# Retuned load splits for the tail tiles and the last tile of a row-wise max-abs kernel

A Trainium2 kernel in Tile, reviewed for correctness before it was run.

## The reference

~~~python
import numpy as np
def setup_inputs():
    rows = 8192
    cols = 8192
    return {
        "x": np.random.randn(rows, cols).astype(np.float32),
    }
def reference(
    x: np.ndarray,
) -> np.ndarray:
    return np.linalg.norm(x, ord=np.inf, axis=1)
import numpy as _np_drawn
_drawn = setup_inputs
def setup_inputs():
    _np_drawn.random.seed(21931611)
    return _drawn()
~~~

## The kernel before

This version passed the check below.

~~~python
import copy
import logging
logging.getLogger("concourse").setLevel(logging.ERROR)
from contextlib import ExitStack
import concourse.bass as bass
import concourse.tile as tile
from concourse import bass_utils, mybir
from concourse._compat import with_exitstack
F32 = mybir.dt.float32
X = mybir.AxisListType.X
TAIL = [
    [12672, 3712],
    [4992, 11392],
    [7040, 9344],
    [9344, 7040],
    [3584, 6784, 6016],
    [3968, 4224, 4736, 3456],
    [4096, 3584, 3200, 2944, 2560],
]
LAST = (
    [(0, w) for w in (2176, 1792, 1792, 1664)]
    + [(1, w) for w in (1664, 1408, 1280, 1152, 1024, 896)]
    + [(0, 768), (1, 768)]
)
HEAD, STEP = 32, 8
def segments(loads, cols):
    out, at = [], 0
    for i, w in enumerate(loads):
        end = at + w
        while at < end:
            r = at // cols
            to = min(end, (r + 1) * cols)
            out.append((i, r, at - r * cols, to - at))
            at = to
    return out
def start_first_load_early(nc):
    sp = mybir.EngineType.SP
    first, *rest = nc.main_func.blocks
    for block in rest:
        insts = block.instructions
        for i, ins in enumerate(insts):
            if ins.engine == sp and type(ins).__name__ == "InstDMACopy":
                assert not ins.sync_info.on_wait
                moved = insts[i]
                block.instructions = insts[:i] + insts[i + 1 :]
                head = first.instructions
                at = next(k for k, h in enumerate(head) if h.engine == sp)
                first.instructions = head[:at] + [moved] + head[at:]
                return
def clear_range(nc, clear, first, last):
    instr = list(clear.instr)
    assert instr[13:15] == [clear.ant_dict["range_first"], clear.ant_dict["range_last"]]
    instr[13:15] = [first, last]
    return mybir.InstISA(
        isa_opcode=clear.isa_opcode,
        instr=instr,
        op_name=clear.op_name,
        ant_dict=clear.ant_dict | {"range_first": first, "range_last": last},
        ant_isa_is_sequencer_only=clear.ant_isa_is_sequencer_only,
        verify=clear.verify,
        name=nc.get_next_instruction_name(),
        engine=clear.engine,
        ins=[],
        outs=[],
    )
def finish_on_pool(nc):
    sp, pool = mybir.EngineType.SP, mybir.EngineType.Pool
    body, end = nc.main_func.blocks[-2:]
    last_store = [
        i
        for i in body.instructions
        if i.engine == sp and type(i).__name__ == "InstDMACopy"
    ][-1]
    lane = last_store.sync_info.on_update[0].id
    insts = end.instructions
    src = next(i for i in insts if i.engine == sp)
    assert type(src).__name__ == "InstDrain" and not src.sync_info.on_update
    at = next(k for k, i in enumerate(insts) if type(i).__name__ == "InstISA")
    drain, clear = insts[at - 1], insts[at]
    assert drain.engine == clear.engine == pool
    assert type(drain).__name__ == "InstDrain"
    assert not (drain.sync_info and drain.sync_info.on_wait)
    met = {}
    for i in body.instructions:
        for s in i.sync_info.on_wait if i.sync_info else []:
            met[s.id] = max(met.get(s.id, 0), s.wait_value)
    waits = [s for s in src.sync_info.on_wait if met.get(s.id, 0) < s.wait_value]
    last = [s for s in waits if s.id == lane]
    others = [s for s in waits if s.id != lane]
    assert len(last) == 1 and clear.ant_dict["mode"] == 1
    def wait(waits, updates):
        return mybir.InstEventSemaphore(
            name=nc.get_next_instruction_name(),
            engine=pool,
            ins=[],
            outs=[],
            sync_info=mybir.SyncInfo(on_wait=waits, on_update=updates),
        )
    lo, hi = clear.ant_dict["range_first"], clear.ant_dict["range_last"]
    tail = [wait([s], []) for s in others]
    for a, b in ((lo, lane - 1), (lane + 1, hi)):
        if a <= b:
            tail.append(clear_range(nc, clear, a, b))
    reset = mybir.SyncUpdate(
        sync_type="semaphore",
        id=lane,
        ant_name=last[0].ant_name,
        update_mode="sem-sub-imm",
        update_value=last[0].wait_value,
    )
    tail.append(wait(last, [reset]))
    end.instructions = [i for i in insts[: at - 1] if i.name != src.name] + tail
def rewait(i, waits):
    return copy.replace(
        i,
        sync_info=mybir.SyncInfo(
            on_wait=waits, on_update=list(i.sync_info.on_update)
        ),
    )
def drop_implied_waits(nc):
    sp, dve = mybir.EngineType.SP, mybir.EngineType.DVE
    body = nc.main_func.blocks[-2]
    insts = list(body.instructions)
    counter, seen, upto = None, {}, []
    for i in insts:
        if i.engine != dve or i.sync_info is None:
            continue
        for s in i.sync_info.on_wait:
            assert s.sync_type == "semaphore" and s.wait_mode == "sem-ge-imm"
            seen[s.id] = max(seen.get(s.id, 0), s.wait_value)
        for s in i.sync_info.on_update:
            assert s.update_mode in ("sem-inc", "sem-add-imm")
            assert counter in (None, s.id)
            counter = s.id
            upto += [dict(seen)] * s.update_value
    behind, total = {}, {}
    for n, i in enumerate(insts):
        if i.sync_info is None:
            continue
        waits = i.sync_info.on_wait
        own = max([s.wait_value for s in waits if s.id == counter], default=0)
        if type(i).__name__ == "InstDMACopy":
            (up,) = i.sync_info.on_update
            total[up.id] = total.get(up.id, 0) + up.update_value
            behind[up.id, total[up.id]] = own
            if i.engine == sp and own and len(waits) > 1:
                known = upto[own - 1]
                insts[n] = rewait(
                    i,
                    [
                        s
                        for s in waits
                        if s.id == counter or s.wait_value > known.get(s.id, 0)
                    ],
                )
        elif i.engine == dve and own and len(waits) > 1:
            past = max(behind.get((s.id, s.wait_value), 0) for s in waits)
            if past >= own:
                insts[n] = rewait(i, [s for s in waits if s.id != counter])
    body.instructions = insts
def clear_partials_early(nc):
    pool = mybir.EngineType.Pool
    main, (*_, body, end) = nc.main_func.blocks[0], nc.main_func.blocks
    (clear,) = [i for i in body.instructions if type(i).__name__ == "InstMemset"]
    assert clear.engine == pool and not clear.sync_info.on_wait
    (up,) = clear.sync_info.on_update
    for block in (body, end):
        block.instructions = [
            i
            if i.sync_info is None or all(s.id != up.id for s in i.sync_info.on_wait)
            else rewait(i, [s for s in i.sync_info.on_wait if s.id != up.id])
            for i in block.instructions
            if i.name != clear.name
        ]
    clear = copy.replace(clear, sync_info=mybir.SyncInfo(on_wait=[], on_update=[]))
    head = list(main.instructions)
    at = next(
        k
        for k, i in enumerate(head)
        if i.engine == pool and type(i).__name__ == "InstDrain"
    )
    main.instructions = head[:at] + [clear] + head[at:]
def open_without_vector(nc):
    dve, pool = mybir.EngineType.DVE, mybir.EngineType.Pool
    main = nc.main_func.blocks[0]
    out = []
    for i in main.instructions:
        kind = type(i).__name__
        if i.engine == dve and kind in ("InstDrain", "InstEventSemaphore"):
            continue
        if i.engine == pool and kind == "InstEventSemaphore":
            waits = [
                copy.replace(s, wait_value=s.wait_value - 1)
                for s in i.sync_info.on_wait
            ]
            updates = [
                copy.replace(s, update_value=s.update_value - 1)
                for s in i.sync_info.on_update
            ]
            assert all(s.update_value == 3 for s in updates)
            i = copy.replace(
                i, sync_info=mybir.SyncInfo(on_wait=waits, on_update=updates)
            )
        out.append(i)
    main.instructions = out
@with_exitstack
def kernel_body(
    ctx: ExitStack,
    tc: tile.TileContext,
    x: bass.AP,
    out: bass.AP,
    G: int = 6,
    B: int = 2,
    BUFS: int = 3,
    PAD: int = 256,
    LINE: int = 128,
):
    nc = tc.nc
    P = nc.NUM_PARTITIONS
    rows, cols = x.shape
    W = B * cols
    n_tail = B * (len(TAIL) + 1)
    n_bulk_rows = rows // P - n_tail
    assert n_bulk_rows % (G * B) == 0
    A = n_bulk_rows // (G * B)
    split = n_bulk_rows * P
    x_b = x[:split].rearrange("(a p n b) c -> a n p (b c)", p=P, a=A, n=G, b=B)
    out_b = out[:split].rearrange("(a p n b) -> p a (n b)", p=P, a=A, n=G, b=B)
    x_t = x[split:].rearrange("(p t b) c -> t p (b c)", p=P, b=B)
    out_t = out[split:].rearrange("(p t) -> p t", p=P)
    outp = ctx.enter_context(tc.tile_pool(name="outp", bufs=1))
    sbuf = ctx.enter_context(tc.tile_pool(name="sbuf", bufs=BUFS))
    segs = [segments(loads, cols) for loads in TAIL]
    k_max = max(sum(r == b for _, r, _, _ in s) for s in segs for b in range(B))
    parts_of = [sum(r == b for r, _ in LAST) - 1 for b in range(B)]
    assert sum(parts_of) <= PAD
    r_bulk = outp.tile([P, A, G * B], F32)
    r_tail = outp.tile([P, n_tail], F32)
    part = outp.tile([P, n_tail - B, k_max], F32)
    used = [HEAD, A * G * B, n_tail, (n_tail - B) * k_max]
    gap = -sum(-(-n // STEP) * STEP for n in used) % LINE
    outp.tile([P, gap], F32, name="gap")
    nc.gpsimd.memset(part[:], 0.0)
    def absmax(o, i):
        return nc.vector.reduce_max(
            out=o, in_=i, axis=X, apply_absolute_value=True
        )
    for a in range(A):
        for n in range(G):
            t = sbuf.tile([P, W + PAD], F32, tag="t")
            nc.sync.dma_start(out=t[:, :W], in_=x_b[a, n])
            absmax(
                r_bulk[:, a, n * B : (n + 1) * B],
                t[:, :W].rearrange("p (b c) -> p b c", b=B),
            )
    for i, loads in enumerate(TAIL):
        t = sbuf.tile([P, W + PAD], F32, tag="t")
        todo = segs[i]
        seen = [0] * B
        at = 0
        for j, w in enumerate(loads):
            nc.sync.dma_start(out=t[:, at : at + w], in_=x_t[i][:, at : at + w])
            at += w
            for _, b, c, n in [s for s in todo if s[0] == j]:
                k, lo = seen[b], b * cols + c
                absmax(part[:, i * B + b, k : k + 1], t[:, lo : lo + n])
                seen[b] += 1
    def after(ins, first, kind):
        info = mybir.DependencyInfo(kind, mybir.DependencyReason.SCHED_ONLY)
        tc.add_manual_dep(ins.ins, first.ins.name, info, reason="order")
    t = sbuf.tile([P, W + PAD], F32, tag="t")
    left = parts_of[:]
    col = [0] * B
    at, slot = 0, {}
    ends = [w for _, w in LAST[-B:]]
    lo = W - sum(ends)
    for b in range(B):
        slot[b] = -(-lo // LINE) * LINE + ends[b]
        lo = slot[b] + parts_of[b]
    assert lo <= W + PAD
    for j, (b, w) in enumerate(LAST):
        final = left[b] == 0
        to = slot[b] - w if final else at
        frm = b * cols + col[b]
        nc.sync.dma_start(out=t[:, to : to + w], in_=x_t[len(TAIL)][:, frm : frm + w])
        col[b] += w
        if final:
            r = n_tail - B + b
            absmax(r_tail[:, r : r + 1], t[:, to : slot[b] + parts_of[b]])
        else:
            left[b] -= 1
            k = slot[b] + left[b]
            done = absmax(t[:, k : k + 1], t[:, to : to + w])
            at += w
        if j == 0:
            ins = absmax(r_tail[:, : n_tail - B], part[:])
            after(ins, done, mybir.DependencyClass.NoSync)
        if j == len(LAST) - 3:
            ins = nc.scalar.dma_start(out=out_b, in_=r_bulk[:])
            after(ins, done, mybir.DependencyClass.Sync)
    nc.sync.dma_start(out=out_t, in_=r_tail[:])
    nc.at_finalize(clear_partials_early)
    nc.at_finalize(drop_implied_waits)
    nc.at_finalize(start_first_load_early)
    nc.at_finalize(finish_on_pool)
    nc.at_finalize(open_without_vector)
_INS = ['x']
_OUTS = [((8192,), 'float32')]
def kernel(**inputs):
    import numpy as _np
    import concourse.bacc as _bacc
    import concourse.tile as _tile
    from concourse import mybir as _mybir
    from concourse.bass_utils import run_bass_kernel_spmd as _run
    nc = _bacc.Bacc("TRN2", target_bir_lowering=False, num_devices=1)
    arrays, args = {}, []
    for name in _INS:
        a = _np.ascontiguousarray(inputs[name])
        if a.dtype.kind in "iu":
            a = a.astype(_np.int64)
        arrays[f"in_{name}_dram"] = a
        args.append(nc.dram_tensor(f"in_{name}_dram", a.shape, _mybir.dt.from_np(a.dtype), kind="ExternalInput").ap())
    for i, (shape, dtype) in enumerate(_OUTS):
        dt = _mybir.dt.from_np(_np.dtype(dtype))
        args.append(nc.dram_tensor(f"out_{i}_dram", shape, dt, kind="ExternalOutput").ap())
    with _tile.TileContext(nc) as tc:
        kernel_body(tc, *args)
    r = _run(nc, [arrays], core_ids=[0])
    got = tuple(r.results[0][f"out_{i}_dram"] for i in range(len(_OUTS)))
    return got[0]
~~~

## The change

The kernel computes the largest absolute value of each row of an 8192 by 8192 fp32 matrix, with loads on the SP queue and reductions on the Vector engine. The change picks new chunk widths for six of the seven tail tiles and cuts the last tile into ten loads instead of twelve. The last tile's chunks now mostly alternate between its two rows, and both rows end on 1024-column chunks. The aim is to keep the Vector engine closer behind the DMA stream and shorten the work after the last byte lands.

~~~diff
--- before.py
+++ after.py
@@ -8,20 +8,19 @@
 from concourse._compat import with_exitstack
 F32 = mybir.dt.float32
 X = mybir.AxisListType.X
 TAIL = [
-    [12672, 3712],
-    [4992, 11392],
-    [7040, 9344],
+    [11904, 4480],
     [9344, 7040],
-    [3584, 6784, 6016],
-    [3968, 4224, 4736, 3456],
-    [4096, 3584, 3200, 2944, 2560],
+    [6400, 9984],
+    [9344, 7040],
+    [6016, 3456, 6912],
+    [6144, 5376, 4864],
+    [4352, 3840, 3456, 2432, 2304],
 ]
 LAST = (
-    [(0, w) for w in (2176, 1792, 1792, 1664)]
-    + [(1, w) for w in (1664, 1408, 1280, 1152, 1024, 896)]
-    + [(0, 768), (1, 768)]
+    [(0, 2432), (1, 2304), (0, 2048), (1, 1920), (1, 1664), (0, 1536)]
+    + [(1, 1280), (0, 1152), (0, 1024), (1, 1024)]
 )
 HEAD, STEP = 32, 8
 def segments(loads, cols):
     out, at = [], 0
~~~

## The check

The check is the build for the chip, then a run in the instruction-level simulator with its race detector on. The run must end, and the outputs must be finite and agree with the reference within bounds. The ways it can end:

A. it passes
B. a data race: two accesses to the same memory (SBUF, PSUM or DRAM) that nothing orders, a PSUM bank conflict among them
C. a semaphore race: a wait that different increments can meet, or an increment or clear that is not ordered with a wait and can change what the wait sees
D. deadlock or hang: instructions wait on each other for ever, whether the build finds the cycle, the simulator stops, or the run times out
E. NaN or inf turns up in an output or on the way
F. wrong values: finite, but they differ from the reference by more than the check allows
G. a read of memory that was never written or still holds another tile's data, or an access out of bounds
H. the build refuses the kernel: no space, an operand or instruction that the hardware rules do not allow, or a check of the builder such as low-precision accumulation
I. the chip stops the program with an error

## The review, before the run

Only `TAIL` and `LAST` change, so the review asks whether every quantity derived from them still holds, including the finalize hooks that edit semaphores.

**Coverage.** Every new `TAIL` row sums to W = 16384; for example 6016+3456+6912 and 4352+3840+3456+2432+2304. In `LAST`, row 0 is 2432+2048+1536+1152+1024 = 8192 and row 1 is 2304+1920+1664+1280+1024 = 8192. `len(TAIL)` stays 7, so `n_tail` = 16, there are 48 bulk rows per partition, and A = 4.

**`part`.** The largest segment count for one row is 3, from row 1 of the last tail entry. Its first two loads end exactly at 8192, and `segments` handles that without an empty piece. `k_max` stays 3, and `gap` stays 112. Unwritten cells hold the memset's 0.0, which is neutral for a maximum of absolute values.

**Last tile layout.** `parts_of` = [4, 4] and `ends` = [1024, 1024]. `lo` starts at 14336, already a multiple of 128, so `slot[0]` = 15360. Then 15364 rounds up to 15488 and `slot[1]` = 16512. The final `lo` is 16516, under 16640.
- Non-final chunks fill 0..14336.
- Row 0's final chunk fills 14336..15360, with partials in 15360..15363.
- Row 1's final chunk fills 15488..16512, with partials in 16512..16515.
- Nothing overlaps, and each final `absmax` reads only written columns.

`LAST[-B:]` is still row 0 then row 1, which `ends[b]` needs. Each row's fifth chunk is the one that finds `left[b] == 0`.

**`done`.** At `j == len(LAST) - 3` = 7 the chunk is (0, 1152). It is not final, so `done` is that trip's own instruction. At j = 0 it is also set.

**Vector read-after-write.** Row 0's final reduce now directly follows the partial from j = 7 that it reads. The Trainium skill's page "VectorE: DVE Perf Modes" says program order does not make this safe. Tile emits a wait on the Vector counter. `drop_implied_waits` removes it only if the awaited load itself waited for that count. The load at j = 8 has no such Vector wait, so the wait stays. Row 1's final reduce needs only j = 6, which is covered by the wait before it.

At j = 0 the slot-release wait can be dropped. The first load of that tile carries the same Vector count, so order is kept through the DMA.

**DMA lanes.** The skill's page "DMA: Bandwidth & Descriptors" warns against two DMAs in flight on one semaphore. Assume eight lanes used in turn. The first `LAST` load is number 43 and its lane was last used by load 35, the first load of `TAIL[5]`. The Vector count it waits for only covers `TAIL[4]`, so `s.wait_value > known.get(s.id, 0)` keeps the lane wait. The old split was alike: load 44 against load 36, also in `TAIL[5]`. `TAIL[6]`'s first load has six loads in the two tiles before it, so its lane wait is implied. Later loads in a tile have no Vector wait and are not edited.

**End of kernel.** There are 55 HWDGE DMAs instead of 58, so the last store moves to another lane. `finish_on_pool` reads that lane from the instruction, takes the amount to subtract from its wait, and guards empty clear ranges with `if a <= b`. Load lanes are met by Vector waits. The ACT store sits within three DMAs of the end, so it shares no lane with the last store; its wait lands in `others` before the clears.

**Slots.** There are still 32 tiles of tag `t` over three buffers in the same order. No hook adds a wait that could close a cycle. Early memset, first load and opening barrier are untouched: the first write to `part` still follows load 24, issued after that barrier.

**Numerics.** A maximum of fp32 absolute values is exact under any split.

The place deserving least trust is `drop_implied_waits` with `finish_on_pool`, because lane numbers shift. Both derive their values from the instructions.

Chances: A 94%, B 1.5%, C 1.5%, D 0.5%, E 0.3%, F 0.7%, G 0.5%, H 0.8%, I 0.2%.

Forecast: A.

## The result

The version passed the check.

## An earlier try

An earlier version of this change was refused by the build:

~~~text
AssertionError: tensor_tensor on nc.gpsimd: max with in0 dt.float32, in1 dt.float32 and out dt.float32 has no Pool-engine datapath: with a floating-point out the Pool engine runs only pow, or add, subtract and mult on floating-point inputs (neuron-cc: NCC_IBIR766 "the Pool engine only supports pow/add/subtract/mult for float TensorTensor", or NCC_IXCG966 / NCC_IXCG083 when in0 is a 32- or 64-bit integer); use nc.vector.tensor_tensor
  line 403, in kernel: kernel_body(tc, *args)
  line 330, in kernel_body: n = halve(t, help_at, h)
  line 277, in halve: nc.gpsimd.tensor_tensor(
~~~

From that version to this one:

~~~diff
--- before.py
+++ after.py
@@ -8,18 +8,19 @@
 from concourse._compat import with_exitstack
 F32 = mybir.dt.float32
 X = mybir.AxisListType.X
-WHOLE = 5
-SHARED = [
-    [(8960, 0, 6144, 2), (7424, 0, 0, 0)],
-    [(7808, 0, 3072, 3), (5632, 1, 2048, 3), (2944, 0, 0, 0)],
+TAIL = [
+    [11904, 4480],
+    [9344, 7040],
+    [6400, 9984],
+    [9344, 7040],
+    [6016, 3456, 6912],
+    [6144, 5376, 4864],
+    [4352, 3840, 3456, 2432, 2304],
 ]
 LAST = (
-    [(0, 2944, 0, 0), (0, 2944, 1536, 4), (0, 1664, 0, 0)]
-    + [(1, w, 0, 0) for w in (1408, 1280, 1152, 896, 768, 768, 640, 640)]
-    + [(0, 640, 0, 0), (1, 640, 0, 0)]
+    [(0, 2432), (1, 2304), (0, 2048), (1, 1920), (1, 1664), (0, 1536)]
+    + [(1, 1280), (0, 1152), (0, 1024), (1, 1024)]
 )
-FOLDS = 3
-JOIN = 2
 HEAD, STEP = 32, 8
 def segments(loads, cols):
     out, at = [], 0
@@ -217,9 +218,7 @@
     P = nc.NUM_PARTITIONS
     rows, cols = x.shape
     W = B * cols
-    tiles = WHOLE + len(SHARED) + 1
-    n_tail = B * tiles
-    n_shared = B * len(SHARED)
+    n_tail = B * (len(TAIL) + 1)
     n_bulk_rows = rows // P - n_tail
     assert n_bulk_rows % (G * B) == 0
     A = n_bulk_rows // (G * B)
@@ -230,34 +229,14 @@
     out_t = out[split:].rearrange("(p t) -> p t", p=P)
     outp = ctx.enter_context(tc.tile_pool(name="outp", bufs=1))
     sbuf = ctx.enter_context(tc.tile_pool(name="sbuf", bufs=BUFS))
-    jobs = []
-    count = [[0] * B for _ in SHARED]
-    for i, loads in enumerate(SHARED):
-        segs = segments([w for w, *_ in loads], cols)
-        assert sum(w for w, *_ in loads) == W
-        for j, (w, row, h, lag) in enumerate(loads):
-            raw = []
-            for _, b, c, n in [s for s in segs if s[0] == j]:
-                if h and b == row:
-                    c, n = c + h, n - h
-                if n:
-                    raw.append((b, b * cols + c, n))
-                    count[i][b] += 1
-            help_at = next(
-                (b * cols + c for q, b, c, _ in segs if q == j and b == row), None
-            )
-            if h:
-                count[i][row] += 1
-            jobs.append((i, w, raw, row, help_at, h, lag))
-    k_max = max(max(c) for c in count)
-    parts_of = [
-        sum(1 + (h > 0) for r, _, h, _ in LAST if r == b) - 1 for b in range(B)
-    ]
+    segs = [segments(loads, cols) for loads in TAIL]
+    k_max = max(sum(r == b for _, r, _, _ in s) for s in segs for b in range(B))
+    parts_of = [sum(r == b for r, _ in LAST) - 1 for b in range(B)]
     assert sum(parts_of) <= PAD
     r_bulk = outp.tile([P, A, G * B], F32)
     r_tail = outp.tile([P, n_tail], F32)
-    part = outp.tile([P, n_shared, k_max], F32)
-    used = [HEAD, A * G * B, n_tail, n_shared * k_max]
+    part = outp.tile([P, n_tail - B, k_max], F32)
+    used = [HEAD, A * G * B, n_tail, (n_tail - B) * k_max]
     gap = -sum(-(-n // STEP) * STEP for n in used) % LINE
     outp.tile([P, gap], F32, name="gap")
     nc.gpsimd.memset(part[:], 0.0)
@@ -265,22 +244,6 @@
         return nc.vector.reduce_max(
             out=o, in_=i, axis=X, apply_absolute_value=True
         )
-    def halve(t, lo, h):
-        assert h % (8 << FOLDS) == 0
-        nc.scalar.activation(
-            out=t[:, lo : lo + h],
-            in_=t[:, lo : lo + h],
-            func=mybir.ActivationFunctionType.Abs,
-        )
-        for _ in range(FOLDS):
-            h //= 2
-            nc.gpsimd.tensor_tensor(
-                out=t[:, lo : lo + h],
-                in0=t[:, lo : lo + h],
-                in1=t[:, lo + h : lo + 2 * h],
-                op=mybir.AluOpType.max,
-            )
-        return h
     for a in range(A):
         for n in range(G):
             t = sbuf.tile([P, W + PAD], F32, tag="t")
@@ -289,88 +252,48 @@
                 r_bulk[:, a, n * B : (n + 1) * B],
                 t[:, :W].rearrange("p (b c) -> p b c", b=B),
             )
-    for i in range(WHOLE):
+    for i, loads in enumerate(TAIL):
         t = sbuf.tile([P, W + PAD], F32, tag="t")
-        nc.sync.dma_start(out=t[:, :W], in_=x_t[i])
-        absmax(
-            r_tail[:, i * B : (i + 1) * B],
-            t[:, :W].rearrange("p (b c) -> p b c", b=B),
-        )
+        todo = segs[i]
+        seen = [0] * B
+        at = 0
+        for j, w in enumerate(loads):
+            nc.sync.dma_start(out=t[:, at : at + w], in_=x_t[i][:, at : at + w])
+            at += w
+            for _, b, c, n in [s for s in todo if s[0] == j]:
+                k, lo = seen[b], b * cols + c
+                absmax(part[:, i * B + b, k : k + 1], t[:, lo : lo + n])
+                seen[b] += 1
     def after(ins, first, kind):
         info = mybir.DependencyInfo(kind, mybir.DependencyReason.SCHED_ONLY)
         tc.add_manual_dep(ins.ins, first.ins.name, info, reason="order")
-    last = None
-    def vector(o, i):
-        nonlocal last
-        ins = absmax(o, i)
-        if last is not None:
-            after(ins, last, mybir.DependencyClass.NoSync)
-        last = ins
-        return ins
-    due = []
-    step = 0
-    def folded():
-        while due and due[0][0] <= step:
-            _, o, i = due.pop(0)
-            vector(o, i)
-    free = [[0] * B for _ in SHARED]
-    t, now, at = None, -1, 0
-    for i, w, raw, row, help_at, h, lag in jobs:
-        if i != now:
-            t = sbuf.tile([P, W + PAD], F32, tag="t")
-            now, at = i, 0
-        nc.sync.dma_start(
-            out=t[:, at : at + w], in_=x_t[WHOLE + i][:, at : at + w]
-        )
-        at += w
-        def slot_of(b):
-            k, free[i][b] = free[i][b], free[i][b] + 1
-            return part[:, i * B + b, k : k + 1]
-        if h:
-            n = halve(t, help_at, h)
-            due.append((step + lag, slot_of(row), t[:, help_at : help_at + n]))
-            due.sort(key=lambda d: d[0])
-        for b, lo, n in raw:
-            vector(slot_of(b), t[:, lo : lo + n])
-        folded()
-        step += 1
     t = sbuf.tile([P, W + PAD], F32, tag="t")
     left = parts_of[:]
     col = [0] * B
     at, slot = 0, {}
-    ends = [LAST[-B + b][1] for b in range(B)]
+    ends = [w for _, w in LAST[-B:]]
     lo = W - sum(ends)
     for b in range(B):
         slot[b] = -(-lo // LINE) * LINE + ends[b]
         lo = slot[b] + parts_of[b]
     assert lo <= W + PAD
-    for j, (b, w, h, lag) in enumerate(LAST):
-        final = j >= len(LAST) - B
+    for j, (b, w) in enumerate(LAST):
+        final = left[b] == 0
         to = slot[b] - w if final else at
         frm = b * cols + col[b]
-        nc.sync.dma_start(out=t[:, to : to + w], in_=x_t[tiles - 1][:, frm : frm + w])
+        nc.sync.dma_start(out=t[:, to : to + w], in_=x_t[len(TAIL)][:, frm : frm + w])
         col[b] += w
         if final:
-            assert left[b] == 0 and not due
             r = n_tail - B + b
-            vector(r_tail[:, r : r + 1], t[:, to : slot[b] + parts_of[b]])
+            absmax(r_tail[:, r : r + 1], t[:, to : slot[b] + parts_of[b]])
         else:
-            if h:
-                n = halve(t, to, h)
-                left[b] -= 1
-                k = slot[b] + left[b]
-                due.append((step + lag, t[:, k : k + 1], t[:, to : to + n]))
-                due.sort(key=lambda d: d[0])
             left[b] -= 1
             k = slot[b] + left[b]
-            done = vector(t[:, k : k + 1], t[:, to + h : to + w])
+            done = absmax(t[:, k : k + 1], t[:, to : to + w])
             at += w
-        folded()
-        step += 1
-        if j == JOIN:
-            vector(
-                r_tail[:, n_tail - B - n_shared : n_tail - B], part[:]
-            )
+        if j == 0:
+            ins = absmax(r_tail[:, : n_tail - B], part[:])
+            after(ins, done, mybir.DependencyClass.NoSync)
         if j == len(LAST) - 3:
             ins = nc.scalar.dma_start(out=out_b, in_=r_bulk[:])
             after(ins, done, mybir.DependencyClass.Sync)
~~~

## Why

The change touches only the tables `TAIL` and `LAST`. As far as the code shows, the kernel holds because the new widths meet the conditions the code puts on them, and what depends on them is recomputed from them or read from the emitted instructions.

**Shapes.** Every `TAIL` entry sums to 16384, and each row of `LAST` sums to 8192. The largest count of pieces for one row is still 3, reached by row 1 of the last tail entry, so `part` keeps its size. Cells no `absmax` writes hold 0.0 from `nc.gpsimd.memset(part[:], 0.0)`, which cannot raise a maximum of absolute values. Widths that fell short of these sums would have left part of a row unread and made that maximum too small wherever the true one lay there (not run).

**Layout of the last tile.** The eight non-final chunks fill columns 0 to 14336. Row 0's final chunk and partials occupy 14336 to 15364, and row 1's occupy 15488 to 16516, below W + PAD = 16640. This rests on `ends = [w for _, w in LAST[-B:]]`, which needs the last two entries to be the final chunk of each row. Had one row ended earlier in the list, `ends` would describe the wrong chunks and the areas could overlap (not run).

**Partial read by the next reduction.** Counting `LAST` from zero, trip 7 is (0, 1152) and trip 8 is row 0's final chunk. Trip 8's reduction reads the column that trip 7's reduction has just written on the same engine. In the old table the trip just before row 0's final one belonged to row 1. The wait on the Vector counter must therefore survive `drop_implied_waits`. It is removed only under `if past >= own:`, where `past` is the Vector count the awaited load itself waited for. By the code as read, trip 8's load has no such wait on that partial, so the wait stays. A looser condition there could have left the read unordered (not run).

**DMA lanes.** Assume eight lanes taken in turn. There are 24 bulk loads and 19 tail loads, so the first `LAST` load is number 43, counting from zero, and shares a lane with load 35, the first of `TAIL[5]`. Its slot comes from the tile of `TAIL[4]`, so the Vector count it waits for does not show that load 35 has landed. The test `s.wait_value > known.get(s.id, 0)` keeps the lane wait. Without it, increments of load 43 could help meet the wait for load 35, which is a semaphore race (not run).

**The end.** Loads and stores fall from 58 to 55, which moves the last store to another lane under the same assumption. `finish_on_pool` takes the lane from `last_store.sync_info.on_update[0].id` and the amount from `last[0].wait_value`. Under it, a written-in lane number would have gone stale with this table.

**The earlier try.** It was refused because its `halve` called `nc.gpsimd.tensor_tensor` with an fp32 `max`, for which the tool says the Pool engine has no datapath. This version drops that helper and keeps every reduction on Vector's `reduce_max`. The refusal came while `kernel_body` was being traced, so it says nothing about the finalize hooks or the semaphores.

**Not settled.** No run leaves out one wait or one hook, and no list of emitted waits or lanes is shown. The pass covers the whole; which wait is indispensable is an inference from the code. Whether the new widths are faster is not shown.

## On a chip

The pass leaves open whether the hand-edited waits, the early first load and the Pool-side ending behave the same with real engine and DMA timing. The Trainium skill's page "VectorE: DVE Perf Modes" reports stale reads on trn2 between two consecutive Vector instructions with no semaphore between them, so the kept Vector wait matters there. No chip run is shown.

## The review in hindsight

The forecast was right. A useful step was to follow the changed order of `LAST` into the hooks: the review saw that "Row 0's final reduce now directly follows the partial from j = 7 that it reads" and closed it with the condition in `drop_implied_waits`. It treated the lane of load 43 the same way, with counted load numbers.

One place is thin. "Load lanes are met by Vector waits" explains why `finish_on_pool` drops those waits from Pool, but not what makes Pool's range clears come after those Vector waits. The hook keeps the earlier part of the end block, apart from the SP drain, through `insts[: at - 1]`, whose contents are not printed, so that ordering was taken on trust. The hook is unchanged and also passed with the old tables. The eight lanes used in turn were stated openly as an assumption.

## What to carry to other kernels

When only a table of chunk sizes changes, recompute what is derived from it: sums, piece counts, column ranges and the number of DMAs. Then check every pass that edits semaphores against the new order, above all where a reduction now reads what the instruction just before it wrote, and where a DMA reuses the semaphore of one that may still be in flight. Before moving work to another engine, check that the engine supports that operation for the dtype; the earlier try was refused for an fp32 maximum on the Pool engine.
